# A change to a kernel

A Trainium2 kernel in Tile for eight cores. Each change is traced through the code before it is run; then its result is given, and at the end why.

## The inputs

From the reference program:

~~~python
D_MODEL = 1024
BATCH = 1
SEQ = 4096
DEPTH = 1
CHUNK = 64
GLA_WIDTH = D_MODEL // 2
GLA_HEADS = 4
GLA_DV = GLA_WIDTH // GLA_HEADS
GLA_DK = GLA_DV // 2
GLA_KW = GLA_HEADS * GLA_DK
GLA_LOWRANK = 16
GLA_GATE_NORM = 16.0
HG_WIDTH = D_MODEL // 2
HG_EXPAND = 128
HG_HEADS = HG_WIDTH // HG_EXPAND
HG_DK = HG_EXPAND
HG_DV = HG_WIDTH // HG_HEADS
IN_WIDTHS = [GLA_KW, GLA_KW, GLA_WIDTH, GLA_WIDTH, GLA_LOWRANK,
             HG_WIDTH, HG_WIDTH, HG_WIDTH, HG_WIDTH, 2 * D_MODEL]
IN_TOTAL = int(sum(IN_WIDTHS))
IN_SPLITS = [int(s) for s in np.cumsum(IN_WIDTHS)[:-1]]
EPS = 1e-6
LB_FLOOR = 1e-30
kernel_name = "hybrid_gla_hgrn2_chunk_causal_adaln"
_drawn_inputs = setup_float32
def setup_float32(seed: int = 0) -> dict:
    key = jax.random.key(0)
    ks = jax.random.split(key, 16)
    D = D_MODEL
    nrm = jax.random.normal
    f32 = jnp.float32
    return {
        "x": nrm(ks[0], (BATCH, SEQ, D), f32),
        "c": nrm(ks[1], (BATCH, D), f32),
        "norm_w": 1.0 + 0.02 * nrm(ks[2], (DEPTH, D), f32),
        "ada_w": nrm(ks[3], (DEPTH, D, 3 * D), f32) * D ** -0.5,
        "ada_b": 0.02 * nrm(ks[4], (DEPTH, 3 * D), f32),
        "w_in": nrm(ks[5], (DEPTH, D, IN_TOTAL), f32) * D ** -0.5,
        "gla_wa2": nrm(ks[6], (DEPTH, GLA_LOWRANK, GLA_KW), f32) * GLA_LOWRANK ** -0.5,
        "gla_ba": 0.1 * nrm(ks[7], (DEPTH, GLA_KW), f32),
        "gla_norm_w": 1.0 + 0.02 * nrm(ks[8], (DEPTH, GLA_DV), f32),
        "hgrn_gamma": nrm(ks[9], (DEPTH, HG_WIDTH), f32),
        "hgrn_norm_w": 1.0 + 0.02 * nrm(ks[10], (DEPTH, HG_DV), f32),
        "merge_b": 0.02 * nrm(ks[11], (DEPTH, 2 * D), f32),
        "w_up_gla": nrm(ks[12], (DEPTH, GLA_WIDTH, D), f32) * GLA_WIDTH ** -0.5,
        "w_up_hgrn": nrm(ks[13], (DEPTH, HG_WIDTH, D), f32) * HG_WIDTH ** -0.5,
        "w_out": nrm(ks[14], (DEPTH, D, D), f32) * D ** -0.5,
        "final_norm_w": 1.0 + 0.02 * nrm(ks[15], (D,), f32),
    }
def setup_float32(seed=0):
    import zlib
    import numpy as np
    out = dict(_drawn_inputs(seed))
    spreads = {}
    factors = {'norm_w': 4.44,
     'gla_ba': 2.875,
     'gla_norm_w': 8.0,
     'hgrn_norm_w': 8.0,
     'merge_b': 8.0,
     'final_norm_w': 2.846}
    for name, (base, spread) in spreads.items():
        noise = np.random.default_rng([zlib.crc32(name.encode()), seed]).standard_normal(out[name].shape)
        drawn = base * np.exp(spread * noise) if base else spread * noise
        out[name] = __import__('jax').numpy.asarray(drawn.astype(out[name].dtype))
    for name, factor in factors.items():
        out[name] = (out[name] * factor).astype(out[name].dtype)
    return out
def setup_inputs():
    return {k: jnp.asarray(v).astype(jnp.bfloat16) for k, v in setup_float32(0).items()}
~~~

## The kernel

This version passes the check below.

~~~python
import math
from contextlib import ExitStack
import ml_dtypes
import numpy as np
import concourse.bass as bass
from concourse import mybir
from concourse.kernels.custom_comms.operand import DstId, remote_transfer
from concourse.libnrt import PhysicalAddress, get_dma_mask_from_physical, logical_to_physical_core_id
F32 = mybir.dt.float32
BF16 = mybir.dt.bfloat16
F32R = mybir.dt.float32r
ACT = mybir.ActivationFunctionType
ALU = mybir.AluOpType
ET = mybir.EngineType
P = 128
NB = 4
GROUPS = [list(range(8))]
C_GQ, C_GK, C_GV, C_GZ, C_LR, C_HQ, C_HF, C_HI, C_HZ, C_MG = (
    0, 256, 512, 1024, 1536, 1552, 2064, 2576, 3088, 3600)
LN_SHIFT = 50
def input_shard_spec():
    return {
        "x": (None, ("core_a", "core_b", "hbm"), None),
        "c": (None, ("core_a", "core_b", "hbm")),
        "ada_w": (None, ("core_a", "core_b", "hbm"), None),
    }
def _consts():
    ident = np.eye(P, dtype=np.float32)
    l = np.arange(P)
    tri = ((l[:, None] // 64 == l[None, :] // 64) & (l[:, None] > l[None, :])).astype(np.float32)
    ind = (l[:, None] // 64 == np.arange(2)[None, :]).astype(np.float32)
    ones = np.ones((P, P), np.float32)
    onehot = np.zeros((P, 8, 32), np.float32)
    onehot[:, np.arange(8), np.arange(8) // 3] = 1.0
    return np.concatenate([ident, tri, tri / 16, ones, ind, ind / 16, onehot.reshape(P, 256)],
                          axis=1).astype(ml_dtypes.bfloat16)
def kernel(tc, ins, outs):
    nc = tc.nc
    out = outs[0][:, :, :].flatten_outer_dims()
    ctab = nc.inline_tensor(_consts(), name="ctab")
    before = (np.arange(8)[None, :] < np.arange(8)[:, None]).astype(np.float32)
    ptab = nc.inline_tensor((np.arange(P)[:, None] % 64 == np.arange(P)[None, :] % 64).astype(np.float32), name="ptab")
    mtab = nc.inline_tensor(np.concatenate([before, 1 - before], axis=1), name="mtab")
    w_in = ins["w_in"][0, :, :].rearrange("(t p) c -> p t c", p=P)
    x_dr = ins["x"][0, :, :].rearrange("(b p) d -> p b d", p=P)
    ada = ins["ada_w"][0, :, :]
    def after(inst, dep, sync=False):
        cls = mybir.DependencyClass.Sync if sync else mybir.DependencyClass.NoSync
        tc.add_manual_dep(inst.ins, dep.ins.name,
                          mybir.DependencyInfo(cls, mybir.DependencyReason.DATA), reason="order")
    with ExitStack() as es:
        def pool(name, bufs=1, stack=es, **kw):
            return stack.enter_context(tc.tile_pool(name=name, bufs=bufs, **kw))
        es.enter_context(tc.manual_schedule(engines={ET.PE, ET.Activation, ET.DVE, ET.SP}))
        cst = pool("cst")
        wp = pool("wp", 8)
        dram = pool("dram", space=bass.MemoryType.DRAM)
        es4, es2, es1 = ExitStack(), ExitStack(), ExitStack()
        proj = pool("proj", stack=es4, reuse_waits="tile", side="right")
        st = pool("st", stack=es2, reuse_waits="tile", side="right")
        ps = pool("ps", 8, space=bass.MemoryType.PSUM)
        def bank(dtype=F32, name="bank"):
            return ps.tile([P, 512], dtype, name=name, tag="ps")
        def ctile(shape, dtype, name):
            return cst.tile(shape, dtype, name=name)
        wt = {}
        def wtile(n, cw, rows=8):
            wt[n] = wp.tile([P, rows, cw], BF16, name="w_" + n, tag="w" if cw > 16 else "wlr",
                            bufs=8 if cw > 16 else 1)
            return wt[n]
        def wload(n, cw, src, rows=8):
            return nc.sync.dma_start(out=wtile(n, cw, rows)[:], in_=src)
        es0 = ExitStack()
        early = pool("early", stack=es0)
        xs = ctile([P, NB, 1024], BF16, "xs")
        adaw = early.tile([P, 3072], BF16, name="adaw")
        whf = wtile("hf", 512)
        cT = ctile([P, 1], BF16, "cT")
        ck = ctile([P, 772], BF16, "ck")
        early_p = ctile([32, P], BF16, "early_p")
        nc.scalar.preload_act_table_set("natural_log_exp_and_others")
        nc.scalar.dma_start(out=cT[:], in_=ins["c"][0, :].rearrange("(p o) -> p o", o=1))
        nc.scalar.dma_start(out=early_p[24:32, :], in_=ins["norm_w"][0, :].rearrange("(t p) -> t p", p=P))
        nc.gpsimd.dma_start(out=early_p[0:24, :], in_=ins["ada_b"][0, :].rearrange("(t p) -> t p", p=P))
        nc.sync.dma_start(out=adaw[:, 0:1024], in_=ada[:, 0:1024])
        nc.sync.dma_start(out=xs[:, 0, 0:768], in_=x_dr[:, 0, 0:768])
        nc.sync.dma_start(out=adaw[:, 1024:2048], in_=ada[:, 1024:2048])
        nc.sync.dma_start(out=xs[:, 0, 768:1024], in_=x_dr[:, 0, 768:1024])
        nc.sync.dma_start(out=ck[:, 0:P], in_=ctab[:, 0:P])
        nc.sync.dma_start(out=xs[:, 1, :], in_=x_dr[:, 1, :])
        def load_hf(t, n):
            return nc.sync.dma_start(out=whf[:, t:t + n, :], in_=w_in[:, t:t + n, C_HF:C_HF + 512])
        load_hf(0, 1)
        load_hf(1, 1)
        idle = early.tile([P, 512], BF16, name="idle")
        nc.vector.memset(idle[:], 0.0)
        scratch = bank()
        def keep_warm(n, w=512):
            for _ in range(n):
                nc.tensor.matmul(scratch[:, 0:w], lhsT=idle[:, 0:P], rhs=idle[:, 0:w], start=True, stop=True)
        ident, tri, tri16, ones = (ck[:, i * P:(i + 1) * P] for i in range(4))
        ind, ind16 = ck[:, 512:514], ck[:, 514:516]
        onehot = ck[:, 516:772].rearrange("p (h m) -> p h m", h=8)
        small = ctile([18, P], BF16, "small")
        nc.gpsimd.dma_start(out=small[0:16, :], in_=ins["merge_b"][0, :].rearrange("(t p) -> t p", p=P))
        nc.gpsimd.dma_start(out=small[16:17, :], in_=ins["gla_norm_w"][0:1, :])
        nc.gpsimd.dma_start(out=small[17:18, :], in_=ins["hgrn_norm_w"][0:1, :])
        def const_col(v, name):
            t = ctile([P, 1], F32, name)
            nc.vector.memset(t[:], v)
            return t
        epsb = const_col(1e-6, "epsb")
        oneb = const_col(1.0, "oneb")
        lnb = const_col(1e-30 * 2.0 ** LN_SHIFT, "lnb")
        sclg = const_col(math.log(64 ** -0.5), "sclg")
        sclh = const_col(math.log(128 ** -0.5), "sclh")
        ce = ctile([P, 1], F32, "ce")
        nc.scalar.activation(ce[:], cT[:], ACT.Exp, scale=-1.0)
        nc.vector.tensor_scalar_add(ce[:], ce[:], 1.0)
        nc.vector.reciprocal(ce[:], ce[:])
        cact = ctile([P, 1], BF16, "cact")
        nc.vector.tensor_mul(cact[:], ce[:], cT[:])
        mod_mine = ctile([P, 16], F32, "mod_mine")
        mod_all = ctile([P, 9, 16], F32, "mod_all")
        smT = ctile([P, 50], F32, "smT")
        hnw = ctile([P, 1], F32, "hnw")
        mbh = ctile([P, 16], F32, "mbh")
        payt = ctile([P, 398], F32, "pay")
        ssx = ctile([P, NB, 2], F32, "ssx")
        rx = ctile([P, NB], F32, "rx")
        hT = ctile([P, 8, 512], BF16, "hT")
        modf = ctile([P, 16], F32, "modf")
        s1 = ctile([P, 8], F32, "s1")
        tps = {}
        def square_act(b, i, cs):
            junk = early.tile([P, 1024], BF16, name="junk", bufs=2)
            nc.scalar.activation(junk[:, cs], xs[:, b, cs], ACT.Square, accum_out=ssx[:, b, i:i + 1])
        def square_dve(b, i, cs):
            junk = early.tile([P, 1024], BF16, name="junkv", bufs=2)
            nc.vector.scalar_tensor_tensor(junk[:, cs], xs[:, b, cs], 1.0, xs[:, b, cs], ALU.mult, ALU.mult,
                                           accum_out=ssx[:, b, i:i + 1])
        def mean_eps(b):
            nc.vector.tensor_scalar(ssx[:, b, 0:1], ssx[:, b, 0:1], 1.0 / 1024, 1e-6, ALU.mult, ALU.add)
            return ssx[:, b, 0:1]
        def square_rows(b):
            square_act(b, 1, slice(384, 1024))
            square_dve(b, 0, slice(0, 384))
            return mean_eps(b)
        def mod_cols(pp, c0, n):
            return [nc.tensor.matmul(pp[:, i:i + 1], lhsT=adaw[:, (c0 + i) * P:(c0 + i + 1) * P], rhs=cact[:],
                                     start=True, stop=True) for i in range(n)]
        keep_warm(8)
        mp = bank()
        mod_mm = mod_cols(mp, 0, 8)
        keep_warm(2, 64)
        mod_mm += mod_cols(mp[:, 8:16], 8, 8)
        keep_warm(1, 160)
        square_act(0, 0, slice(0, 768))
        rest = mean_eps(0)
        square_act(0, 1, slice(768, 1024))
        nc.vector.tensor_copy(mod_mine[:], mp[:, 0:16])
        with tc.collective(replica_groups=GROUPS, shared_outs=[mod_all[:, 0:8, :]], sems=1) as cc:
            inc = cc.remote_dma_broadcast_einops(mod_all[:, 0:8, :], mod_mine[:], remote_sem=cc.sems[0],
                                                 repeat="R p f -> S p R f")
            mod_trigger = cc.last_trigger
            cc.wait_inc(cc.sems[0], inc, acquire=[mod_all[:, 0:8, :]])
        sp = bank(BF16)
        nc.tensor.transpose(sp[:, 0:32], early_p[:], ident[0:32, 0:32])
        nc.vector.tensor_copy(smT[:, 0:32], sp[:, 0:32])
        nc.vector.tensor_copy(mod_all[:, 8, :], sp[:, 0:16])
        after(load_hf(2, 1), mod_mm[8], sync=True)
        load_hf(3, 1)
        load_hf(4, 2)
        nc.sync.dma_start(out=xs[:, 2, :], in_=x_dr[:, 2, :])
        load_hf(6, 2)
        nc.sync.dma_start(out=xs[:, 3, :], in_=x_dr[:, 3, :])
        wload("lr", 16, w_in[:, :, C_LR:C_LR + 16])
        wload("gk", 256, w_in[:, :, C_GK:C_GK + 256])
        nc.sync.dma_start(out=adaw[:, 2048:3072], in_=ada[:, 2048:3072])
        wa2 = ctile([113, 256], BF16, "wa2")
        nc.gpsimd.memset(wa2[:], 0.0)
        for j in range(4):
            after(nc.gpsimd.dma_start(out=wa2[32 * j:32 * j + 16, :], in_=ins["gla_wa2"][0, :, :]), mod_trigger)
        after(nc.gpsimd.dma_start(out=wa2[112:113, :], in_=ins["gla_ba"][0:1, :]), mod_trigger)
        nc.sync.dma_start(out=ck[:, P:772], in_=ctab[:, P:772])
        for n, c0, cw in [("gv", C_GV, 512), ("hi", C_HI, 512)]:
            wload(n, cw, w_in[:, :, c0:c0 + cw])
        pid = nc.sync.partition_id()
        maskt = ctile([P, 16], F32, "maskt")
        nc.sync.dma_start(
            out=maskt[:], in_=mtab[bass.ds(pid, 1), :].partition_broadcast(P).rearrange("p a b -> p (a b)"))
        for n, c0, cw in [("gq", C_GQ, 256), ("hq", C_HQ, 512), ("gz", C_GZ, 512), ("hz", C_HZ, 512)] + [
                ("mg%d" % i, C_MG + 512 * i, 512) for i in range(4)]:
            wload(n, cw, w_in[:, :, c0:c0 + cw])
        for n, k in (("ug", "w_up_gla"), ("uh", "w_up_hgrn")):
            wload(n, 1024, ins[k][0, :, :].rearrange("(t p) c -> p t c", p=P), rows=4)
        wo_dr = ins["w_out"][0, :, :].rearrange("(t p) c -> p t c", p=P)
        for i in range(2):
            wload("o%d" % i, 512, wo_dr[:, :, i * 512:(i + 1) * 512])
        fnw = ctile([P, 1024], BF16, "fnw")
        nc.sync.dma_start(out=fnw[:], in_=ins["final_norm_w"][:].partition_broadcast(P))
        def rstd_rows(b, rest):
            r = rx[:, b:b + 1]
            nc.scalar.activation(r, ssx[:, b, 1:2], ACT.Ln, scale=1.0 / 1024, bias=rest)
            nc.scalar.activation(r, r, ACT.Exp, scale=-0.5)
        diags = {}
        def diag_rows(b):
            diags[b] = early.tile([P, P], BF16, name="diag", bufs=2)
            nc.vector.tensor_scalar_mul(diags[b][:], ident, rx[:, b:b + 1])
        ACT_T = (2, 5, 6, 7)
        DVE_T = (0, 1, 3, 4)
        def where(b, t):
            return tps[b][1][:, ACT_T.index(t), :] if t in ACT_T else tps[b][0][:, DVE_T.index(t), :]
        def transpose_rows(b):
            tps[b] = [ps.tile([P, 4, P], F32, name="tps", tag="ps") for _ in range(2)]
            for t in range(8):
                nc.tensor.matmul(where(b, t), lhsT=xs[:, b, t * P:(t + 1) * P], rhs=diags[b][:],
                                 start=True, stop=True)
        def modulate(b, ts=range(8)):
            cols = slice(b * P, (b + 1) * P)
            for t in ts:
                src = where(b, t)
                if t in ACT_T:
                    nc.scalar.activation(hT[:, t, cols], src, ACT.Identity, scale=s1[:, t:t + 1],
                                         bias=modf[:, t:t + 1])
                else:
                    nc.vector.tensor_scalar(hT[:, t, cols], src, s1[:, t:t + 1], modf[:, t:t + 1],
                                            ALU.mult, ALU.add)
        rstd_rows(0, rest)
        diag_rows(0)
        keep_warm(2)
        keep_warm(1, 128)
        transpose_rows(0)
        keep_warm(1)
        square_act(1, 1, slice(0, 1024))
        nc.vector.tensor_reduce(modf[:], mod_all[:].rearrange("p r f -> p f r"), mybir.AxisListType.X, ALU.add)
        nc.vector.scalar_tensor_tensor(s1[:], modf[:, 8:16], 1.0, smT[:, 24:32], ALU.add, ALU.mult)
        rstd_rows(1, epsb[:])
        modulate(0, range(4))
        diag_rows(1)
        modulate(0, range(4, 8))
        sfp = pool("sfp", stack=es1, side="right", reuse_waits="tile")
        sf = [sfp.tile([P, 512], F32, name="sf%d" % b, bufs=1) for b in range(NB)]
        hf_ps = {}
        def hf(b, ts):
            if b not in hf_ps:
                hf_ps[b] = bank()
            for t in ts:
                nc.tensor.matmul(hf_ps[b][:], lhsT=hT[:, t, b * P:(b + 1) * P], rhs=whf[:, t, :],
                                 start=(t == 0), stop=(t == 7))
        def forget(b):
            nc.scalar.activation(sf[b][:], hf_ps[b][:], ACT.Sigmoid)
        hf(0, range(4))
        transpose_rows(1)
        hf(0, range(4, 6))
        modulate(1, range(4))
        rest = square_rows(2)
        modulate(1, range(4, 6))
        rstd_rows(2, rest)
        diag_rows(2)
        modulate(1, range(6, 8))
        hf(1, range(4))
        hf(0, range(6, 8))
        hf(1, range(4, 6))
        transpose_rows(2)
        rest = square_rows(3)
        modulate(2, range(5))
        rstd_rows(3, rest)
        diag_rows(3)
        modulate(2, range(5, 8))
        hf(1, range(6, 8))
        hf(2, range(4))
        transpose_rows(3)
        modulate(3)
        nc.scalar.preload_act_table_set("sigmoid_and_others")
        hf(2, range(4, 8))
        hf(3, range(8))
        for b in range(4):
            forget(b)
        nc.scalar.preload_act_table_set("natural_log_exp_and_others")
        gp = bank()
        mod_cols(gp, 16, 8)
        sp2 = bank(BF16)
        nc.tensor.transpose(sp2[:, 0:18], small[:], ident[0:18, 0:18])
        nc.vector.tensor_copy(smT[:, 32:50], sp2[:, 0:18])
        nc.vector.tensor_copy(payt[:, 390:398], gp[:, 0:8])
        nc.vector.tensor_scalar_mul(hnw[:], smT[:, 49:50], -1.0)
        nc.vector.tensor_scalar_mul(mbh[:], smT[:, 32:48], 0.5)
        es0.close()
        def proj_nat(b, n, c0, cw):
            pp = bank()
            for t in range(8):
                nc.tensor.matmul(pp[:, 0:cw], lhsT=hT[:, t, b * P:(b + 1) * P], rhs=wt[n][:, t, c0:c0 + cw],
                                 start=(t == 0), stop=(t == 7))
            return pp
        def proj_T(n, c0, m):
            pp = bank()
            for t in range(8):
                nc.tensor.matmul(pp[0:m, :], lhsT=wt[n][:, t, c0:c0 + m], rhs=hT[:, t, :],
                                 start=(t == 0), stop=(t == 7))
            return pp
        ph = pool("ph", 2, stack=es1, reuse_waits="tile")
        sring = pool("sring", 3, stack=es1, reuse_waits="tile")
        lh = [ph.tile([P, 512], BF16, name="lh%d" % b, bufs=1) for b in range(NB)]
        lg = [ph.tile([P, 512], BF16, name="lg%d" % b, bufs=1) for b in range(2)]
        zs = proj.tile([P, 8, 512], BF16, name="zs")
        qx = proj.tile([P, 6, 512], BF16, name="qx")
        Sbf = proj.tile([P, 8, 6, P], BF16, name="Sbf")
        pay = payt[:, 0:384].bitcast(BF16)
        decay = ctile([P, 8, 6], F32, "decay")
        cumG = ctile([P, 8, 6], F32, "cumG")
        ecum = ctile([P, 8, 6], F32, "ecum")
        glr = st.tile([113, 512], BF16, name="glr")
        kraw = ph.tile([P, NB, 256], BF16, name="kraw", bufs=1)
        nc.gpsimd.memset(glr[:], 1.0)
        def lnf(b):
            lf32 = ph.tile([P, 512], F32, name="lf32")
            nc.scalar.activation(lf32[:], sf[b][:], ACT.Ln, scale=2.0 ** LN_SHIFT, bias=lnb[:])
            nc.vector.tensor_scalar_add(lh[b][:], lf32[:], -LN_SHIFT * math.log(2.0))
        def ypair(g):
            yp = bank()
            for i in range(2):
                b = 2 * g + i
                nc.tensor.matmul(yp[:, i * 256:(i + 1) * 256], lhsT=glr[:, b * P:(b + 1) * P], rhs=wa2[:],
                                 start=True, stop=True)
            ya = ph.tile([P, 512], F32, name="ya")
            nc.scalar.activation(ya[:], yp[:], ACT.Abs)
            nc.scalar.activation(ya[:], ya[:], ACT.Exp, scale=-1.0)
            nc.scalar.activation(ya[:], ya[:], ACT.Ln, bias=oneb[:])
            nc.vector.scalar_tensor_tensor(lg[g][:], yp[:], 0.0, ya[:], ALU.min, ALU.subtract)
        state, vbuf = {}, {}
        def decays(b):
            lgb = lg[b // 2][:, (b % 2) * 256:(b % 2) * 256 + 256]
            gh = bank()
            nc.tensor.matmul(gh[:], lhsT=tri, rhs=lh[b][:], start=True, stop=True)
            gg = bank()
            nc.tensor.matmul(gg[:, 0:256], lhsT=tri16, rhs=lgb, start=True, stop=True)
            for h in range(4):
                nc.tensor.matmul(gg[:, 256 + 2 * h:258 + 2 * h], lhsT=lh[b][:, h * P:(h + 1) * P], rhs=ind,
                                 start=True, stop=True)
            for h in range(2):
                nc.tensor.matmul(gg[:, 264 + 2 * h:266 + 2 * h], lhsT=lgb[:, h * P:(h + 1) * P], rhs=ind16,
                                 start=True, stop=True)
            eh = ph.tile([P, 512], F32, name="eh")
            nc.scalar.activation(eh[:], gh[:], ACT.Exp, bias=sclh[:])
            eg = ph.tile([P, 256], F32, name="eg")
            nc.scalar.activation(eg[:], gg[:, 0:256], ACT.Exp, bias=sclg[:])
            gend = gg[:, 256:268].rearrange("p (h c) -> p c h", c=2)
            nc.scalar.activation(decay[:, 2 * b:2 * b + 2, :], gend, ACT.Exp)
            kh = ph.tile([P, 512], BF16, name="kh")
            nc.vector.scalar_tensor_tensor(kh[:], sf[b][:], 1.0, eh[:], ALU.subtract, ALU.mult)
            kg = ph.tile([P, 256], BF16, name="kg")
            nc.vector.tensor_mul(kg[:], kraw[:, b, :], eg[:])
            for c in range(2):
                n = 2 * b + c
                if n == 0:
                    nc.vector.tensor_copy(cumG[:, 0, :], gend[:, 0, :])
                else:
                    nc.vector.tensor_add(cumG[:, n, :], cumG[:, n - 1, :], gend[:, c, :])
            state[b] = dict(kh=kh, kg=kg)
        def keys(g):
            pk = bank()
            for i in range(2):
                b = 2 * g + i
                for t in range(8):
                    nc.tensor.matmul(pk[:, i * 256:(i + 1) * 256], lhsT=hT[:, t, b * P:(b + 1) * P],
                                     rhs=wt["gk"][:, t, :], start=(t == 0), stop=(t == 7))
            nc.vector.tensor_copy(kraw[:, 2 * g:2 * g + 2, :], pk[:].rearrange("p (a k) -> p a k", a=2))
        def vals(b, n, dst):
            pv = proj_nat(b, n, 0, 512)
            v = ph.tile([P, 512], BF16, name=dst)
            nc.scalar.copy(v[:], pv[:])
            vbuf[b, dst] = v
        def chunk_states(b):
            kh, kg, gv, hv = state[b]["kh"], state[b]["kg"], vbuf[b, "gv"], vbuf[b, "hv"]
            dh, dg = [bank(), bank()], [bank(), bank()]
            for h in range(4):
                for q0 in (0, 64):
                    for c in range(2):
                        r = slice(64 * c, 64 * c + 64)
                        nc.tensor.matmul(dh[c][q0:q0 + 64, h * P:(h + 1) * P],
                                         lhsT=kh[r, h * P + q0:h * P + q0 + 64], rhs=hv[r, h * P:(h + 1) * P],
                                         start=True, stop=True, tile_position=(64 * c, q0))
            for g in range(4):
                q0 = 64 * (g % 2)
                for c in range(2):
                    r = slice(64 * c, 64 * c + 64)
                    nc.tensor.matmul(dg[c][q0:q0 + 64, (g // 2) * P:(g // 2 + 1) * P],
                                     lhsT=kg[r, g * 64:(g + 1) * 64], rhs=gv[r, g * P:(g + 1) * P],
                                     start=True, stop=True, tile_position=(64 * c, q0))
            for c in range(2):
                n = 2 * b + c
                last = n == 7
                S = None if last else sring.tile([P, 6, P], F32, name="S")
                for j in range(6):
                    d = dh[c][:, j * P:(j + 1) * P] if j < 4 else dg[c][:, (j - 4) * P:(j - 3) * P]
                    dst = pay[:, j * P:(j + 1) * P] if last else S[:, j, :]
                    if n == 0:
                        nc.vector.tensor_copy(dst, d)
                    else:
                        nc.vector.scalar_tensor_tensor(dst, state["S"][:, j, :], decay[:, n, j:j + 1], d,
                                                       ALU.mult, ALU.add)
                if not last:
                    nc.gpsimd.tensor_copy(Sbf[:, n, :, :], S[:])
                state["S"] = S
        plr = bank()
        for t in range(8):
            j = t // 2
            nc.tensor.matmul(plr[32 * j:32 * j + 16, :], lhsT=wt["lr"][:, t, :], rhs=hT[:, t, :],
                             start=(t % 2 == 0), stop=(t % 2 == 1), tile_position=(0, 32 * j))
        for j in range(4):
            nc.vector.tensor_copy(glr[32 * j:32 * j + 16, :], plr[32 * j:32 * j + 16, :])
        lnf(0)
        keys(0)
        ypair(0)
        lnf(1)
        keys(1)
        lnf(2)
        lnf(3)
        ypair(1)
        vals(0, "gv", "gv")
        decays(0)
        vals(0, "hi", "hv")
        decays(1)
        for b in range(1, NB):
            vals(b, "gv", "gv")
            chunk_states(b - 1)
            vals(b, "hi", "hv")
            if b < NB - 1:
                decays(b + 1)
        nc.scalar.activation(ecum[:], cumG[:], ACT.Exp)
        nc.vector.tensor_copy(payt[:, 384:390], ecum[:, 7, :])
        nc.scalar.preload_act_table_set("silu_and_others")
        def queries(i):
            pq = proj_T("gq" if i < 2 else "hq", (i if i < 2 else i - 2) * P, P)
            if i < 2:
                nc.scalar.copy(qx[:, i, :], pq[:])
            else:
                nc.scalar.activation(qx[:, i, :], pq[:], ACT.Silu)
        queries(0)
        chunk_states(3)
        es1.close()
        rec = st.tile([P, 8, 398], F32, name="rec")
        with tc.collective(replica_groups=GROUPS, shared_outs=[rec[:]], sems=1) as cc:
            inc = cc.remote_dma_broadcast_einops(rec[:], payt[:], remote_sem=cc.sems[0], repeat="R p f -> S p R f")
            cc.wait_inc(cc.sems[0], inc, acquire=[rec[:]])
        apr = st.tile([P, 7, 6], F32, name="apr")
        wgt = st.tile([P, 7, 6], F32, name="wgt")
        S0 = st.tile([P, 6, P], F32, name="S0")
        gpool = pool("gpool", reuse_waits="tile")
        es3 = ExitStack()
        mid = pool("mid", stack=es3, reuse_waits="tile")
        gates = gpool.tile([P, 16, 512], BF16, name="gates")
        og = ctile([P, 8, 512], BF16, "og")
        def out_gates(i):
            pz = proj_T("gz" if i < 4 else "hz", (i % 4) * P, P)
            nc.scalar.activation(zs[:, i, :], pz[:], ACT.Silu)
        for i in range(1, 6):
            queries(i)
        for i in range(8):
            out_gates(i)
        ghalf = ctile([P, 8], F32, "ghalf")
        nc.vector.tensor_reduce(ghalf[:], rec[:, :, 390:398].rearrange("p r f -> p f r"), mybir.AxisListType.X, ALU.add)
        nc.vector.tensor_add(ghalf[:], ghalf[:], smT[:, 16:24])
        nc.vector.tensor_scalar_mul(ghalf[:], ghalf[:], 0.5)
        grow_dr = dram.tile([1, 1024], F32, name="grow_dr")
        grow = ctile([P, 1024], BF16, "grow")
        nc.gpsimd.dma_start(out=grow_dr[0, :].rearrange("(t p) -> p t", p=P), in_=ghalf[:])
        nc.gpsimd.dma_start(out=grow[:], in_=grow_dr[0:1, :].partition_broadcast(P).rearrange("p a b -> p (a b)"))
        lower = maskt[:, 0:7].unsqueeze(2).broadcast_to([P, 7, 6])
        upper = maskt[:, 8:15].unsqueeze(2).broadcast_to([P, 7, 6])
        nc.vector.tensor_mul(apr[:], rec[:, 0:7, 384:390], lower)
        nc.vector.tensor_add(apr[:], apr[:], upper)
        nc.vector.memset(wgt[:, 6, :], 1.0)
        for i in range(5, -1, -1):
            nc.vector.tensor_mul(wgt[:, i, :], wgt[:, i + 1, :], apr[:, i + 1, :])
        nc.vector.tensor_mul(wgt[:], wgt[:], lower)
        for i in range(7):
            for j in (4, 5, 0, 1):
                src = rec[:, i, j * 64:(j + 1) * 64].bitcast(BF16)
                dst = S0[:, j, :]
                if i == 0:
                    nc.vector.tensor_scalar_mul(dst, src, wgt[:, i, j:j + 1])
                else:
                    nc.vector.scalar_tensor_tensor(dst, src, wgt[:, i, j:j + 1], S0[:, j, :], ALU.mult, ALU.add)
            term = st.tile([P, 2, P], F32, name="term", bufs=2)
            acc = S0[:, 2:4, :]
            nc.gpsimd.tensor_mul(acc if i == 0 else term[:], rec[:, i, 128:256].bitcast(BF16).rearrange(
                "p (a v) -> p a v", a=2), wgt[:, i, 2:4].unsqueeze(2).broadcast_to([P, 2, P]))
            if i:
                nc.gpsimd.tensor_add(acc, acc, term[:])
        def local_state(n, j):
            return pay[:, j * P:(j + 1) * P] if n == 7 else Sbf[:, n, j, :]
        for j in (4, 5, 0, 1):
            for n in range(8):
                nc.vector.scalar_tensor_tensor(Sbf[:, n, j, :], S0[:, j, :], ecum[:, n, j:j + 1], local_state(n, j),
                                               ALU.mult, ALU.add)
        for j in (2, 3):
            carried = st.tile([P, 8, P], F32, name="carried")
            nc.gpsimd.tensor_mul(carried[:], S0[:, j:j + 1, :].broadcast_to([P, 8, P]),
                                 ecum[:, :, j:j + 1].broadcast_to([P, 8, P]))
            nc.gpsimd.tensor_add(Sbf[:, 0:7, j, :], carried[:, 0:7, :], Sbf[:, 0:7, j, :])
            folded = nc.gpsimd.tensor_add(Sbf[:, 7, j, :], carried[:, 7, :], local_state(7, j))
        for i in range(2):
            for t in range(8):
                after(nc.gpsimd.tensor_mul(wt["o%d" % i][:, t, :], wt["o%d" % i][:, t, :],
                                           grow[:, i * 512:(i + 1) * 512]), folded)
        def merge_gate(i):
            pm = bank()
            for t in range(8):
                nc.tensor.matmul(pm[:, 0:384], lhsT=wt["mg%d" % (i // 4)][:, t, (i % 4) * P:(i % 4) * P + P],
                                 rhs=hT[:, t, 0:384], start=(t == 0), stop=(t == 7))
            return lambda: nc.scalar.activation(gates[:, i, 0:384], pm[:, 0:384], ACT.Tanh, scale=0.5,
                                                bias=mbh[:, i:i + 1])
        def merge_gates_tail(i0, n):
            pm = bank()
            for k in range(n):
                i = i0 + k
                for t in range(8):
                    nc.tensor.matmul(pm[:, k * P:(k + 1) * P],
                                     lhsT=wt["mg%d" % (i // 4)][:, t, (i % 4) * P:(i % 4) * P + P],
                                     rhs=hT[:, t, 384:512], start=(t == 0), stop=(t == 7))
            for k in range(n):
                i = i0 + k
                nc.scalar.activation(gates[:, i, 384:512], pm[:, k * P:(k + 1) * P], ACT.Tanh, scale=0.5,
                                     bias=mbh[:, i:i + 1])
        sqs = [mid.tile([P, 512], BF16, name="sq%d" % h) for h in range(8)]
        def read_out(heads):
            po = {h: bank() for h in heads}
            def rows(h):
                return slice(64 * (h % 2), 64 * (h % 2) + 64) if h < 4 else slice(0, P)
            def pos(h):
                return dict(tile_position=(64 * (h % 2), 0)) if h < 4 else {}
            def src(h):
                return (h // 2, 4 + h // 2) if h < 4 else (h - 2, h - 4)
            for n in range(8):
                cs = slice(64 * n, 64 * n + 64)
                for h in heads:
                    i, j = src(h)
                    nc.tensor.matmul(po[h][:, cs], lhsT=Sbf[rows(h), n, j, :], rhs=qx[rows(h), i, cs],
                                     start=True, stop=True, **pos(h))
            for h in heads:
                nc.scalar.activation(sqs[h][:], po[h][:], ACT.Square)
                nc.vector.scalar_tensor_tensor(og[:, h, :], po[h][:], smT[:, 48:49] if h < 4 else hnw[:],
                                               zs[:, h, :], ALU.mult, ALU.mult)
        mg = iter(range(16))
        def fill(n):
            for _ in range(n):
                merge_gate(next(mg))()
        fill(1)
        read_out((0, 1))
        read_out((2, 3))
        fill(2)
        for h in range(4, 8):
            read_out((h,))
            if h < 7:
                fill(1)
        late_gate = merge_gate(next(mg))
        pn = bank()
        for h in range(8):
            nc.tensor.matmul(pn[32 * (h % 3):32 * (h % 3) + 32, :], lhsT=onehot[:, h, :], rhs=sqs[h][:],
                             start=(h < 3), stop=(h > 4), tile_position=(0, 32 * (h % 3)))
        rs = mid.tile([96, 512], F32, name="rs")
        rsb = mid.tile([96, 512], BF16, name="rsb")
        rbc = mid.tile([P, 9, 512], BF16, name="rbc")
        rs_dr = dram.tile([9, 512], BF16, name="rs_dr")
        nc.scalar.preload_act_table_set("natural_log_exp_and_others")
        nc.scalar.activation(rs[:], pn[0:96, :], ACT.Ln, scale=1.0 / P, bias=epsb[0:96, :])
        nc.scalar.activation(rsb[:], rs[:], ACT.Exp, scale=-0.5)
        nc.scalar.preload_act_table_set("silu_and_others")
        late_gate()
        for g in range(3):
            nc.sync.dma_start(out=rs_dr[3 * g:3 * g + 3, :], in_=rsb[32 * g:32 * g + 3, :])
        for g in range(3):
            nc.sync.dma_start(out=rbc[:, 3 * g:3 * g + 3, :], in_=rs_dr[3 * g:3 * g + 3, :].partition_broadcast(P))
        fill(9)
        for h in (0, 3, 6, 1, 4, 7, 2, 5):
            nc.vector.tensor_mul(og[:, h, :], og[:, h, :], rbc[:, 3 * (h % 3) + h // 3, :])
        es3.close()
        es2.close()
        es4.close()
        fin = pool("fin", 2, reuse_waits="tile")
        land = pool("land", 1, reuse_waits="tile", side="right")
        arrived = [land.tile([P, 7, 1024], BF16, name="arrived%d" % b) for b in range(NB)]
        sent = [fin.tile([P, 1024], BF16, name="yo%d" % b, bufs=1) for b in range(NB)]
        x3 = fin.tile([P, 2, 512], BF16, name="x3", bufs=1)
        fnw3 = fin.tile([P, 512], BF16, name="fnw3", bufs=1)
        pairs = fin.tile([P, P], F32, name="pairs", bufs=1)
        for h in range(2):
            cols = slice(512 * h, 512 * h + 512)
            nc.sync.dma_start(out=x3[64 * h:64 * h + 64, :, :],
                              in_=ins["x"][0, 384:512, cols].rearrange("(a p) d -> p a d", p=64))
            nc.sync.dma_start(out=fnw3[64 * h:64 * h + 64, :], in_=ins["final_norm_w"][cols].partition_broadcast(64))
        nc.sync.dma_start(out=pairs[:], in_=ptab[:, :])
        def up_merge(r0, n, mT=None, parts=(0, 4), between=None):
            rows = slice(r0, r0 + n)
            mT = mT or fin.tile([P, 8, n], BF16, name="mT%d" % n)
            for d in parts:
                up = [bank()[:, 0:4 * n] for _ in range(2)]
                for side in range(2):
                    for i in range(4):
                        for v in range(4):
                            nc.tensor.matmul(up[side][:, i * n:(i + 1) * n],
                                             lhsT=wt["ug" if side == 0 else "uh"][:, v, (d + i) * P:(d + i + 1) * P],
                                             rhs=og[:, side * 4 + v, rows], start=(v == 0), stop=(v == 3))
                        if between and side == 0 and i == 1:
                            between()
                part = []
                for side in range(2):
                    t = fin.tile([P, 4, n], BF16, name="t%d_%d" % (side, n))
                    nc.vector.scalar_tensor_tensor(t[:], gates[:, 8 * side + d:8 * side + d + 4, rows], 1.0,
                                                   up[side].rearrange("p (a r) -> p a r", a=4), ALU.add, ALU.mult)
                    part.append(t)
                nc.vector.tensor_add(mT[:, d:d + 4, :], part[0][:], part[1][:])
            return mT
        def rstd(dst, total):
            nc.scalar.activation(dst[:], total, ACT.Ln, scale=1.0 / 1024, bias=epsb[:])
            nc.scalar.activation(dst[:], dst[:], ACT.Exp, scale=-0.5)
        def out_proj(b, mT):
            y = fin.tile([P, 1024], F32, name="y", bufs=1)
            ss = fin.tile([P, 2], F32, name="ss")
            po = [bank(), bank()]
            for t4 in (0, 4):
                for half in range(2):
                    for t in range(t4, t4 + 4):
                        nc.tensor.matmul(po[half][:], lhsT=mT[:, t, :], rhs=wt["o%d" % half][:, t, :],
                                         start=(t == 0), stop=(t == 7))
            for half in range(2):
                cs = slice(half * 512, half * 512 + 512)
                nc.vector.tensor_add(y[:, cs], po[half][:], xs[:, b, cs])
                junk2 = fin.tile([P, 512], BF16, name="junk2")
                nc.scalar.activation(junk2[:], y[:, cs], ACT.Square, accum_out=ss[:, half:half + 1])
            r = fin.tile([P, 1], F32, name="r")
            nc.vector.tensor_add(r[:], ss[:, 0:1], ss[:, 1:2])
            rstd(r, r[:])
            nc.vector.scalar_tensor_tensor(sent[b][:], y[:], r[:], fnw[:], ALU.mult, ALU.mult)
        def half_cols(po, mT, ts, cs, first):
            for t in ts:
                for h in range(2):
                    nc.tensor.matmul(po[64 * h:64 * h + 64, 0:cs.stop - cs.start], lhsT=mT[:, t, :],
                                     rhs=wt["o%d" % h][:, t, cs], start=(first and t == 0), stop=(t == 7),
                                     tile_position=(0, 64 * h))
        def add_x(po, a, cs):
            for h in range(2):
                nc.tensor.matmul(po[64 * h:64 * h + 64, 0:cs.stop - cs.start], lhsT=ident[:, 64 * h:64 * h + 64],
                                 rhs=x3[:, a, cs], start=True, stop=False, tile_position=(0, 64 * h))
        def tables(name):
            nc.scalar.preload_act_table_set(name)
        for b in range(3):
            mT = up_merge(b * P, P)
            merge_gates_tail(2 * b, 2)
            tables("natural_log_exp_and_others")
            out_proj(b, mT)
            tables("silu_and_others")
        merge_gates_tail(6, 2)
        merge_gates_tail(8, 4)
        merge_gates_tail(12, 4)
        tables("natural_log_exp_and_others")
        m0 = up_merge(384, 64)
        ylast = fin.tile([P, 1024], F32, name="y", bufs=1)
        ya, yb = ylast[:, 0:512], ylast[:, 512:1024]
        ss3 = fin.tile([P, 4], F32, name="ss3", bufs=1)
        yw = fin.tile([P, 512], BF16, name="yw", bufs=1)
        jlast = fin.tile([P, 512], BF16, name="junk2")
        def out_half(po, mT, cols, first, done):
            for i, cs in enumerate(cols):
                half_cols(po[i], mT, range(4), cs, first)
            for i, cs in enumerate(cols):
                half_cols(po[i], mT, range(4, 8), cs, False)
                done(i, po[i][:, 0:cs.stop - cs.start], cs)
        acols = [slice(0, 320), slice(320, 512)]
        bcols = [slice(0, 320), slice(320, 512)]
        def done_a(i, src, cs):
            nc.vector.tensor_add(yb[:, cs], src, x3[:, 0, cs])
            nc.scalar.activation(jlast[:, cs], yb[:, cs], ACT.Square, accum_out=ss3[:, i:i + 1])
            if i == 1:
                for cs in acols:
                    nc.vector.tensor_mul(ya[:, cs], yb[:, cs], fnw3[:, cs])
        def done_b(i, src, cs):
            nc.scalar.activation(jlast[:, cs], src, ACT.Square, accum_out=ss3[:, 2 + i:3 + i])
            nc.vector.tensor_mul(yw[:, cs], src, fnw3[:, cs])
        out_half([bank(), bank()], m0, acols, True, done_a)
        pb = [bank() for _ in bcols]
        for i, cs in enumerate(bcols):
            add_x(pb[i], 1, cs)
        def scale_a():
            tot = bank()
            nc.scalar.activation(ss3[:, 1:2], ss3[:, 0:1], ACT.Identity, bias=ss3[:, 1:2])
            nc.tensor.matmul(tot[:, 0:1], lhsT=pairs[:].bitcast(F32R), rhs=ss3[:, 1:2].bitcast(F32R), start=True, stop=True)
            r = fin.tile([P, 1], F32, name="r")
            rstd(r, tot[:, 0:1])
            nc.scalar.activation(sent[3][:, 0:512], ya, ACT.Copy, scale=r[:])
        m1 = up_merge(448, 64, parts=(0,))
        up_merge(448, 64, m1, parts=(4,), between=scale_a)
        out_half(pb, m1, bcols, False, done_b)
        tot = bank()
        for i in range(2):
            nc.tensor.matmul(tot[:, 0:1], lhsT=pairs[:].bitcast(F32R), rhs=ss3[:, 2 + i:3 + i].bitcast(F32R),
                             start=(i == 0), stop=(i == 1))
        r = fin.tile([P, 1], F32, name="r")
        rstd(r, tot[:, 0:1])
        nc.vector.tensor_scalar_mul(sent[3][:, 512:1024], yw[:], r[:])
        whole = slice(0, 1024)
        units = [(b, [(slice(0, P), whole, b * P, whole)],
                  [(slice(n * i, n * i + n), whole, b * P + n * i, whole) for i in range(P // n)])
                 for b, n in ((0, 128), (1, 128), (2, 64))]
        cuts = [((0, 32), (32, 64), (64, 96), (96, 128)), ((0, 32), (32, 64), (64, 96), (96, 112), (112, 128))]
        for a in range(2):
            cols, r0 = slice(512 * a, 512 * a + 512), 3 * P + 64 * a
            halves = [slice(512 * h, 512 * h + 512) for h in range(2)]
            units.append((3, [(slice(64 * h, 64 * h + 64), cols, r0, halves[h]) for h in range(2)],
                          [(slice(p0, p1), cols, r0 + p0 % 64, halves[p0 // 64]) for p0, p1 in cuts[a]]))
        out_v = out.rearrange("(r s) d -> s r d", r=8)
        with tc.collective(replica_groups=GROUPS, shared_outs=[t[:] for t in arrived], sems=sum(len(u[2]) for u in units)) as cc:
            for arm in tc.SwitchCoreId([ET.Pool, ET.SP], n=256):
                rank = arm.logical % 8
                cores = [logical_to_physical_core_id(arm.logical - rank + r, arm.node_id_4 & 1, trn_type="TRN2")
                         for r in range(8)]
                masks = [get_dma_mask_from_physical(c, cores[0]) for c in cores]
                root = PhysicalAddress.from_phys(cores[0])
                if rank == 0:
                    cc.wait_entry_barrier(synchronizes=[t[:] for t in arrived])
                sem = iter(cc.sems)
                for b, own, pieces in units:
                    if rank == 0:
                        for pp, cols, r0, oc in own:
                            eng = nc.gpsimd if b == 3 else nc.sync
                            eng.dma_start(out=out_v[r0:r0 + pp.stop - pp.start, 0, oc], in_=sent[b][pp, cols])
                    for pp, cols, r0, oc in pieces:
                        recv = next(sem)
                        if rank:
                            cc.remote_dma_fused([remote_transfer(
                                dst_ids=[DstId(rid=root.rid, pnc=root.pnc)], dma_engine_mask=masks[rank],
                                remote_sem=recv.sem, src=sent[b][pp, cols], dst=arrived[b][pp, rank - 1, cols])])
                        else:
                            cc.wait_inc(recv, sum(m.bit_count() for m in masks[1:]), acquire=[arrived[b][pp, :, cols]])
                            nc.sync.dma_start(out=out_v[r0:r0 + pp.stop - pp.start, 1:8, oc],
                                              in_=arrived[b][pp, :, cols])
~~~

## The check

Each version is built for the chip and then run in the instruction-level simulator with its race detector on. The run must end, and the outputs must be finite and agree with the reference within bounds. A version can fail by a data race, a semaphore race, a deadlock, NaN or inf, wrong values, a read of memory that it has not written, or a refusal by the build. The simulator fills memory that was never written with NaN and refuses most reads of bytes that still belong to an earlier tile. Tile gives a tile its slot at its first write; tiles of one tag take their slots in the order in which the code first writes them, while other ready work may be reordered; a deadlock over slots is found when the kernel is built.

## Change 1, to the kernel above

~~~diff
--- before.py
+++ after.py
@@ -177,10 +177,10 @@
         wload("lr", 16, w_in[:, :, C_LR:C_LR + 16])
         wload("gk", 256, w_in[:, :, C_GK:C_GK + 256])
         nc.sync.dma_start(out=adaw[:, 2048:3072], in_=ada[:, 2048:3072])
-        wa2 = ctile([113, 256], BF16, "wa2")
+        wa2 = ctile([P, 256], BF16, "wa2")
         nc.gpsimd.memset(wa2[:], 0.0)
-        for j in range(4):
-            after(nc.gpsimd.dma_start(out=wa2[32 * j:32 * j + 16, :], in_=ins["gla_wa2"][0, :, :]), mod_trigger)
+        after(nc.gpsimd.dma_start(out=wa2[:].rearrange("(j p) f -> j p f", p=32)[:, 0:16, :],
+                                  in_=ins["gla_wa2"][0:1, :, :].broadcast_to([4, 16, 256])), mod_trigger)
         after(nc.gpsimd.dma_start(out=wa2[112:113, :], in_=ins["gla_ba"][0:1, :]), mod_trigger)
         nc.sync.dma_start(out=ck[:, P:772], in_=ctab[:, P:772])
         for n, c0, cw in [("gv", C_GV, 512), ("hi", C_HI, 512)]:
@@ -321,7 +321,7 @@
             yp = bank()
             for i in range(2):
                 b = 2 * g + i
-                nc.tensor.matmul(yp[:, i * 256:(i + 1) * 256], lhsT=glr[:, b * P:(b + 1) * P], rhs=wa2[:],
+                nc.tensor.matmul(yp[:, i * 256:(i + 1) * 256], lhsT=glr[:, b * P:(b + 1) * P], rhs=wa2[0:113, :],
                                  start=True, stop=True)
             ya = ph.tile([P, 512], F32, name="ya")
             nc.scalar.activation(ya[:], yp[:], ACT.Abs)
~~~

### Trace

1. The hunks, in order.
   - `wa2` grows from `[113, 256]` to `[P, 256]` BF16 in pool `cst`, with its own name and one slot.
   - The loop of four Pool DMAs into `wa2[32 * j:32 * j + 16, :]` becomes one Pool DMA. Its destination is `wa2` viewed as `(j p) f -> j p f`, cut to `[4, 16, 256]`. Its source is `gla_wa2` broadcast to `[4, 16, 256]`.
   - In `ypair`, `rhs=wa2[:]` becomes `rhs=wa2[0:113, :]`. No pool tag, PSUM bank or explicit semaphore changes.

2. Does the taller tile cost space? A row is 256 × 2 = 512 bytes per partition before and after, and the free size is what a partition pays. Nothing grows.

3. Are the added rows 113..127 initialised? `nc.gpsimd.memset(wa2[:], 0.0)` covers the whole tile, so all 128 rows are zero. The matmul reads `wa2[0:113, :]` against `glr[:, b * P:(b + 1) * P]`, which has 113 partitions. K is 113 on both operands, N is 256, and the output is half a bank. The third hunk closes as legal.

4. Do the source and destination shapes agree? `wa2[:]` with p=32 gives j=4, p=32, f=256, and the slice `[:, 0:16, :]` leaves [4, 16, 256]. `ins["gla_wa2"][0:1, :, :]` is [1, 16, 256], broadcast to [4, 16, 256]. Both hold 16384 BF16 elements. There is no cast, and a source may repeat under a broadcast. The shapes are fine.

5. Which destination bytes are meant? The pattern in elements, [step, count], is [32 × 256, 4], [256, 16], [1, 256]. For j=0 the intended partitions are 0..15, for j=2 they are 64..79, and for j=3 they are 96..111. These are the rows the old loop wrote, and row 112 remains for `gla_ba`. By flat arithmetic the view is right.

6. Does a DMA reach those partitions? The middle dim steps 256 elements, one whole row of the tensor, so it steps partitions in a non-leading dim. The Trainium skill, in "DMA: Bandwidth & Descriptors", says such an SBUF-side pattern builds and runs but mis-addresses: the partition comes from dim 0 only and later steps run inside that partition's row. Its example, `(k p) f -> p k f`, differs in order but has the same property. Its exemption is a destination walked through a DGE shape register; this plain static `dma_start` shows no such register.

7. The same DMA by that rule:
   - j=0, p=0 writes partition 0, bytes 0..511 of the `wa2` row, which is correct.
   - j=0, p=1 writes partition 0, bytes 512..1023, past the row's end.
   - j=0, p=15 writes partition 0, bytes 7680..8191.
   - j=2 does the same in partition 64, and j=3 ends in partition 96 at byte 8191.

   Only rows 0, 32, 64 and 96 of `wa2` receive data. Rows 1..15, 33..47, 65..79 and 97..111 keep the memset's zero. Another 7680 bytes after `wa2` in each of four partitions are overwritten.

8. Does the lost data matter? `plr` puts four partial sums over t into rows 32j..32j+15 of `glr`, and `ypair` multiplies each by its copy of `gla_wa2`. With 15 of the 16 low-rank rows zero, `yp` keeps one product of sixteen plus the bias in row 112. `lg` then feeds `decays` (through `tri16` and `ind16`), `eg`, `kg`, `cumG` and the carried states. The values stay finite, since `yp` is finite and `Abs`, `Exp(-a)` and `Ln(1+..)` are bounded, but the GLA decays are wrong in every chunk.

9. Could the stray bytes fail sooner? They lie beyond `wa2` in the same partitions. Which `cst` tile sits there depends on slot placement, which the printed lines do not fix. A race with a neighbour's write is possible, not certain.

10. Ordering: the memset, the new DMA and the `wa2[112:113, :]` DMA all name `wa2`, and Tile tracks overlaps by access. By the pattern as written, row 112 is outside the new DMA. The four `after(..., mod_trigger)` edges shrink to one, and the bias DMA keeps its own. No wait is orphaned and no cycle appears.

11. Would the build refuse? The same skill page says this form builds, and names a compiler rejection only for the plain transposed form. Refusal remains a lesser possibility.

12. Weighing: the tile height, matmul operand, source broadcast and ordering all close. The one fault is the destination whose second dim steps partitions. If the simulator follows the chip's addressing, zeroed low-rank weights give wrong gates on every schedule; damage to neighbours, as a race or otherwise, depends on placement. If it indexes flat, the change is harmless. The forecast is wrong values.

Verdict before the run: it gives wrong values (chance of passing: 36 in 100).

### Result

The version read memory that it had not written, or went out of bounds.

~~~text
concourse.bass_interp.WorkerFailure: Worker process crashed during simulation: 3 (exit code 1), 5 (exit code 1), 8 (exit code 1)
Worker 3 raised ValueError: wa2_222: access pattern [[8192, 4], [1, 4096]] at element offset 0, with 2-byte elements, spans bytes [0, 8192) of each partition, counted from the tensor's first byte there, but the tensor's bytes there are [0, 512). On trn2 a run past the end does not wrap into the next partition: it lands on whatever is allocated after the tensor in the same one. Keep the access inside the tensor, or allocate one tensor that covers the whole range
(The other workers' errors are in this exception's `raised`, and on stderr.)
~~~

## Trying a fix

Step 7 found it: the message's pattern [[8192, 4], [1, 4096]] is its 4 blocks of 16 rows, each running to byte 8192 of one partition in `wa2`'s 512. Repeating on the DRAM side cures it; the copies in the gap rows need zeros in `glr`.

~~~diff
--- before.py
+++ after.py
@@ -180,6 +180,8 @@
         wa2 = ctile([P, 256], BF16, "wa2")
         nc.gpsimd.memset(wa2[:], 0.0)
-        after(nc.gpsimd.dma_start(out=wa2[:].rearrange("(j p) f -> j p f", p=32)[:, 0:16, :],
-                                  in_=ins["gla_wa2"][0:1, :, :].broadcast_to([4, 16, 256])), mod_trigger)
+        wa2_dr = dram.tile([112, 256], BF16, name="wa2_dr")
+        after(nc.gpsimd.dma_start(out=wa2_dr[:, :].rearrange("(j p) f -> j p f", p=16),
+                                  in_=ins["gla_wa2"][0:1, :, :].broadcast_to([7, 16, 256])), mod_trigger)
+        after(nc.gpsimd.dma_start(out=wa2[0:112, :], in_=wa2_dr[:, :]), mod_trigger)
         after(nc.gpsimd.dma_start(out=wa2[112:113, :], in_=ins["gla_ba"][0:1, :]), mod_trigger)
         nc.sync.dma_start(out=ck[:, P:772], in_=ctab[:, P:772])
@@ -313,5 +315,6 @@
         glr = st.tile([113, 512], BF16, name="glr")
         kraw = ph.tile([P, NB, 256], BF16, name="kraw", bufs=1)
-        nc.gpsimd.memset(glr[:], 1.0)
+        nc.gpsimd.memset(glr[0:96, :], 0.0)
+        nc.gpsimd.memset(glr[96:113, :], 1.0)
         def lnf(b):
             lf32 = ph.tile([P, 512], F32, name="lf32")
~~~

The repeat now lies in DRAM, and one DMA fills rows 0 to 111 of `wa2` with partitions in dim 0 alone. The 48 gap rows of `glr` hold zero, so their copies add nothing; row 112 still meets the bias with 1.0. Tile orders the DRAM write before its read. The extra DRAM tile takes 57344 bytes and no SBUF. The repeated source or the view of the DRAM tile could still be refused; a pass is likely. Chance of passing: 86 in 100.

The patched version was refused by the build.

~~~text
[INTERNAL_ERROR] [NCC_INLA001] Unhandled exception with message: === BIR verification failed ===
Reason: Instruction output is consumed by FP32r matmult I-2143 but is not rounded to FP32r
Instruction: I-2072
Opcode: Activation
Instruction Source: (Activation: I-2072)Source Kernel "test_kernel:timed_kernel"File "kernel.py",line 678
~~~

### A second try, on top of the first

The out-of-bounds access on `wa2` no longer shows; a refusal by the build does, and the message names none of the lines the first try touched. By a count of the patched file, line 678 is the `ACT.Square` of `done_a`, whose `accum_out` fills `ss3[:, i:i + 1]` as F32. The F32R matmul it feeds is likely the one in `scale_a`, which reads `ss3[:, 1:2].bitcast(F32R)`: a bitcast relabels the F32 bits and rounds nothing. Those lines also stand in the version that passes, and the message does not show why they are refused now. The repair has to remove the unrounded operand. Reading both operands as F32 does so without any new rounding. The closing matmul reads columns 2 and 3, written by `done_b` as F32, through the same bitcast, so it is mended too.

~~~diff
--- before.py
+++ after.py
@@ -690,5 +690,5 @@
             tot = bank()
             nc.scalar.activation(ss3[:, 1:2], ss3[:, 0:1], ACT.Identity, bias=ss3[:, 1:2])
-            nc.tensor.matmul(tot[:, 0:1], lhsT=pairs[:].bitcast(F32R), rhs=ss3[:, 1:2].bitcast(F32R), start=True, stop=True)
+            nc.tensor.matmul(tot[:, 0:1], lhsT=pairs[:], rhs=ss3[:, 1:2], start=True, stop=True)
             r = fin.tile([P, 1], F32, name="r")
             rstd(r, tot[:, 0:1])
@@ -699,5 +699,5 @@
         tot = bank()
         for i in range(2):
-            nc.tensor.matmul(tot[:, 0:1], lhsT=pairs[:].bitcast(F32R), rhs=ss3[:, 2 + i:3 + i].bitcast(F32R),
+            nc.tensor.matmul(tot[:, 0:1], lhsT=pairs[:], rhs=ss3[:, 2 + i:3 + i],
                              start=(i == 0), stop=(i == 1))
         r = fin.tile([P, 1], F32, name="r")
~~~

No F32R operand remains, so the refused condition cannot arise. `pairs` and `ss3` are F32 tiles already, the shapes, banks and start and stop flags stay, and the sums lose no precision. Whether the simulator has already accepted the staged load of `wa2` is not shown, so a fault there could still surface, as could another refusal hidden by this one. A pass is likely. Chance of passing: 84 in 100.

The patched version passed the check.

The run confirms that the version builds and agrees with the reference; it was not run on a chip. The patch cures both faults. It gives up the single transfer, since two DMAs now carry the copies, and both F32R matmul lines, which issue three matmuls. The staged load and the F32 reads were tested only together. "The F32R matmul it feeds" skips a line: `scale_a` first rewrites `ss3[:, 1:2]` with `ACT.Identity`, also as F32.

## Why change 1 failed

The deciding rule is in the message and in the Trainium skill's "DMA: Bandwidth & Descriptors": a non-leading SBUF dim that steps partitions mis-addresses, and a run past the end does not wrap into the next partition. Before the change, each DMA of the loop took its 16 partitions from dim 0 and wrote 512 bytes in each.

The second fault has its rule in the build's message: an `Activation` output that an FP32r matmul consumes has to be rounded to FP32r by the instruction that produces it. `bitcast(F32R)` does not round. The runs do not show why lines that passed before were refused, so how far that rule reaches stays open; the patch rounds nothing and takes the F32R operands away.

The first fault would also show on a chip: by the skill page the transfer builds and runs, 15 of the 16 low-rank rows in each group miss their data, and 7680 bytes beyond `wa2` are overwritten in four partitions. This was not run on a chip.

The trace in hindsight. Steps 5 to 7 found the cause, and their numbers recount correctly. The error is in step 12: "If the simulator follows the chip's addressing, zeroed low-rank weights give wrong gates on every schedule ... If it indexes flat, the change is harmless." It left out a third case, that the simulator bounds each access.

Step 7 already had the overrun, "partition 0, bytes 512..1023, past the row's end". That is an access out of bounds, refused before any output can be compared. Step 9 asked whether the stray bytes could fail sooner, but considered only a neighbour's bytes and never the tile's own extent. The first line of the result covers this; the list under "The check" does not name it.

Step 6 cited only the partition-step rule; the same page's row on patterns running past their tensor also applies.

Step 8's "The values stay finite" was not shown either, since step 7's stray bytes land in an unnamed tile.

Step 3's "The third hunk" is a slip: the diff has two hunks, and the `rhs` line is in the second.

No step looked at the F32R matmuls, which the change does not touch.

To carry over. For an SBUF-side DMA pattern, for example several DMAs folded into one through a rearranged tile, check that the dims after the first together stay within one partition's row of the tile. A destination walked through a DGE shape register may step partitions in later dims. Otherwise, where one contiguous run passes the row's end, as the message's [1, 4096] does, forecast an out-of-bounds access before any wrong value.
